# A change to a kernel

A Trainium2 kernel in Tile. Each change is traced through the code before it is run; then its result is given, and at the end why.

## The inputs

From the reference program:

~~~python
D_MODEL = 1024
BATCH = 1
SEQ = 256
DEPTH = 2
DEC_BATCH = 8
DEC_SEQ = 8
PAST_LEN = 2048
PAGE_SIZE = 128
MIX = D_MODEL
G_A = MIX // 4
G_B = MIX // 4
G_C = MIX // 4
G_D = MIX // 4
N_MIXERS = 4
HEAD_DIM = 64
A_HEADS = G_A // HEAD_DIM
CHUNK = 128
POOL_WINDOWS = (2, 4, 8, 16)
POOL_GROUPS = len(POOL_WINDOWS)
POOL_GDIM = G_B // POOL_GROUPS
POOL_BUF = max(POOL_WINDOWS) - 1
SCONV_W = 3
DCONV_W = 31
D_FF = 128 * ((8 * D_MODEL // 3 + 127) // 128)
N_ADA = 9
ALPHA = (2 * DEPTH) ** 0.25
BETA = (8 * DEPTH) ** -0.25
SPLIT_SIZES = (G_A, G_A, G_B, G_C, G_C, G_C, G_D, G_D)
IN_COLS = sum(SPLIT_SIZES)
SPLIT_POINTS = tuple(int(s) for s in np.cumsum(SPLIT_SIZES)[:-1])
kernel_name = "hymba_style_conv_pool_sgu_decoder_step"
_first_inputs = setup_inputs
_narrow_inputs = setup_inputs
~~~

The reference program's inputs, by name, type and shape:

~~~text
x_prompt: float32 [1, 256, 1024]
x_sample: float32 [8, 8, 1024]
state_pool: float32 [2, 8, 15, 256]
state_sconv: float32 [2, 8, 2, 256]
state_dconv: float32 [2, 8, 30, 256]
c_prompt: float32 [1, 1024]
c_sample: float32 [8, 1024]
ln_in_g: float32 [1024]
ln_in_b: float32 [1024]
w_ada: float32 [2, 1024, 9216]
b_ada: float32 [2, 9216]
ffn1_w_gate: float32 [2, 1024, 2816]
ffn1_w_up: float32 [2, 1024, 2816]
ffn1_w_down: float32 [2, 2816, 1024]
w_in: float32 [2, 1024, 2048]
sgu_ln_g: float32 [2, 256]
sgu_ln_b: float32 [2, 256]
sgu_w: float32 [2, 4, 128, 128]
sgu_b: float32 [2, 4, 128]
pool_w: float32 [2, 4, 64, 64]
pool_scale: float32 [2, 256]
sconv_w: float32 [2, 3, 256]
dconv_w: float32 [2, 31, 256]
dconv_b: float32 [2, 256]
conv_ln_g: float32 [2, 256]
conv_ln_b: float32 [2, 256]
out_norm_g: float32 [2, 1024]
w_out: float32 [2, 1024, 1024]
ffn2_w_gate: float32 [2, 1024, 2816]
ffn2_w_up: float32 [2, 1024, 2816]
ffn2_w_down: float32 [2, 2816, 1024]
post_ln_g: float32 [2, 3, 1024]
post_ln_b: float32 [2, 3, 1024]
~~~

## The kernel

This version passes the check below. Parts that the changes do not touch are left out, as marked.

~~~python
import numpy as np
import concourse.bass as bass
import concourse.tile as tile
from concourse import mybir
F32 = mybir.dt.float32
F32R = mybir.dt.float32r
AF = mybir.ActivationFunctionType
ALU = mybir.AluOpType
PSUM = bass.MemoryType.PSUM
P = 128
DM = 1024
NK = DM // P
L = 2
DFF = 2816
NF = DFF // P
NP_ = 256
# ... lines 17 to 19 left out
N = NP_ + NS
# ... lines 21 to 37 left out
LOOKAHEAD = 4
CH = 5
AHEAD = (2, 2, 4, 4, 7, 8, 10)
START = "aawaawaawaa"
FIRST = (4, 6, 7)
Z_PRE = (5, 6, 7, 7)
Z_POST = (5, 6, 6, 8)
ADA_LN = (4, 4, 4, 4, 4)
ADA_FFN = (12, 4, 8, 0)
ADA_IN = (8, 4)
ADA_OUT = (4, 4)
RUN = 2
# ... lines 50 to 67 stand in the diff
        nonlocal n
        cols[name] = (n, n + w)
        n += w
    add("ln_in_g", 8)
    add("ln_in_b", 8)
    for l in range(L):
        for i in range(3):
            add(f"pg{l}{i}", 8)
            add(f"pb{l}{i}", 8)
    for l in range(L):
        add(f"b_ada{l}", 72)
        add(f"ong{l}", 8)
        add(f"psc{l}", 2)
        add(f"dcb{l}", 2)
        add(f"clg{l}", 2)
        add(f"clb{l}", 2)
        add(f"scw{l}", 6)
        add(f"dcw{l}", 62)
# ... lines 86 to 89 left out
def ada_parts():
    order = [(0, part, q, 2) for q in (0, 2, 4, 6) for part in (0, 1)]
    for l in range(L):
        for part in range(9):
            if l == 0 and part < 2:
                continue
            order.append((l, part, 0, 8))
# ... lines 97 to 99 left out
for _i, _p in enumerate(ADA):
    _n = _p[3] // 2
    ADA_PIECES += [(_i, _j, _n) for _j in range(_n)]
def ada_schedule():
    at = {0: 8}
    def spread(lo, hi, n):
        runs = n // RUN
        assert n == runs * RUN
        for i in range(runs):
            u = lo + (i * (hi - lo)) // runs
            at[u] = at.get(u, 0) + RUN
    for l in range(L):
        b = l * U_LAYER
        for i, u in enumerate((0, U_IN, U_FFN2)):
# ... lines 114 to 121 left out
def ahead(u):
    return AHEAD[u] if u < len(AHEAD) else u + LOOKAHEAD + 1
class Stream:
    def __init__(self, kk):
        self.kk = kk
        self.total = L * U_LAYER
        self.at = ada_schedule()
        items, nsplit, na = [], 0, 0
        for c in START:
            if c == "a":
                items.append(("a", na))
                na += 1
            else:
                items.append(("w", nsplit // 2))
                nsplit += 2
        for u in range(self.total):
            for _ in range(self.at.get(u, 0) if u else 0):
                items.append(("a", na))
                na += 1
            while nsplit < min(ahead(u), self.total):
                if nsplit % 2 == 0:
                    items.append(("w", nsplit // 2))
                nsplit += 1
        self.items = items
        self.index = {it: i for i, it in enumerate(items)}
        self.left = [2 if it[0] == "w" else 1 for it in items]
        self.tiles = {}
# ... lines 149 to 151 left out
        self.nsplit = 0
# ... lines 153 to 155 left out
        self.hold = False
# ... lines 157 to 161 left out
    def pump(self):
        kk = self.kk
        while self.issued < len(self.items):
# ... lines 165 to 168 left out
            t = kk.raw.tile([P, 2048], F32, tag="raw", name=f"raw{i}")
            src = kk.io["w_main"][n] if kind == "w" else kk.io["w_ada"][n]
            kk.nc.sync.dma_start(t, src)
# ... lines 172 to 181 left out
    def split_hi(self, n):
        kk, out = self.kk, []
        while self.nsplit < min(n, self.total):
            s = self.nsplit
# ... lines 186 to 189 left out
            hi = kk.sp.tile([P, 1024], F32R, tag="whi", name=f"whi{s}")
            lo = kk.sp.tile([P, 1024], F32R, tag="wlo", name=f"wlo{s}")
            kk.nc.scalar.copy(hi, raw)
            self.units[s] = (hi, lo)
            out.append((it, raw, hi, lo))
            self.nsplit += 1
        return out
    def split_lo(self, todo):
        for it, raw, hi, lo in todo:
            self.kk.nc.vector.tensor_tensor(lo, raw, hi, op=ALU.subtract)
            self.done(it)
    def split_until(self, n):
        while self.nsplit < min(n, self.total):
            todo = self.split_hi(self.nsplit + 1)
            assert todo
            self.split_lo(todo)
    def open_budget(self, u=None):
        self.budget += 2 * self.at.pop(self.u + 1 if u is None else u, 0)
    def ada(self, n):
        for _ in range(min(n, self.budget)):
            self.kk.ada_mm(self.ada_next)
            self.ada_next += 1
            self.budget -= 1
    def next_unit(self):
        kk = self.kk
        if not self.defer:
            kk.ada_adv(3)
# ... lines 217 to 219 left out
        kk.ada_adv(1)
        self.u += 1
        todo = [] if self.hold else self.split_hi(ahead(self.u))
# ... lines 223 to 225 left out
        assert self.nsplit > self.u
        for _ in range(min(2, len(self.abg))):
            self.abg.pop(0)()
        self.cur = self.units.pop(self.u)
        self.pos = 0
    def flush_abg(self, n):
        for _ in range(min(n, len(self.abg))):
            self.abg.pop(0)()
    def tile(self, n=1):
        if self.pos == 8:
            self.next_unit()
        assert self.pos + n <= 8
        hi, lo = self.cur
        a, b = self.pos * P, (self.pos + n) * P
        self.pos += n
        return hi[:, a:b], lo[:, a:b]
def sam(ap):
    return ap.rearrange("p (b t) -> p b t", t=NT_S)
class Kern:
# ... lines 245 to 248 left out
        self.raw, self.sp, self.c, self.t, self.ps = pools
# ... lines 250 to 252 left out
        self.st = Stream(self)
    def T(self, name, dt=F32):
        return self.big.tile([P, N], dt, tag="h", name=name)
    def mm(self, name, w=N):
        return self.ps.tile([P, w], F32, tag="mm", bufs=6, name=name)
    def rn(self, name):
        return self.ps.tile([P, 332], F32, tag="rn", bufs=2, name=name)
# ... lines 260 to 264 left out
    def setup(self):
# ... lines 266 to 284 left out
        self.o256 = c.tile([P, P], F32, name="o256")
        nc.vector.memset(self.o256, 1.0 / 256)
        self.mhalf = c.tile([P, 3], F32, name="mhalf")
        nc.vector.memset(self.mhalf, -0.5)
        for l in range(L):
            a0 = PC[f"b_ada{l}"][0]
            v = self.par[:, a0:a0 + 72].rearrange("p (i s k) -> p i s k", s=3, k=8)[:, :, 1:3, :]
            nc.vector.tensor_scalar(v, v, 1.0, None, op0=ALU.add)
# ... lines 293 to 302 left out
        nc.vector.tensor_scalar(rs[:, 0:3], mv[:, :, 1], EPS, None, op0=ALU.add)
        nc.gpsimd.tensor_tensor(rs[:, 3:6], rs[:, 0:3], self.mhalf, op=ALU.pow)
        for b in range(3):
            n = P if b < 2 else NS
            nc.vector.tensor_scalar(xt[b][:n], xt[b][:n], mv[:n, b, 0:1], rs[:n, 3 + b:4 + b],
                                    op0=ALU.subtract, op1=ALU.mult)
        st = self.st
        st.open_budget(0)
        st.keep = 999
        zs = []
        pts = {}
        def turn(k):
            pt = pts[k] = self.mm(f"xtp{k}", 332)
            for b in range(3):
                n = P if b < 2 else NS
                nc.tensor.transpose(pt[:, b * P:b * P + n], xt[b][:n, k * P:(k + 1) * P], self.ident[:n, :n])
        def land(k):
            z = c.tile([P, N], F32, tag="res", bufs=8, name=f"x{k}")
            if k % 2:
                nc.scalar.copy(z, pts.pop(k)[:, 0:N])
            else:
                nc.vector.tensor_copy(z, pts.pop(k)[:, 0:N])
            zs.append(z)
# ... lines 326 to 338 left out
    def setup2(self):
        nc, c = self.nc, self.c
        self.apar = c.tile([P, PLN], F32, name="apar")
        nc.vector.tensor_scalar(self.apar, self.par[:, :PLN], ALPHA, None, op0=ALU.mult)
# ... lines 343 to 347 left out
        for h in (4, 2, 1):
            nc.vector.tensor_tensor(v[:, :, 0:h], v[:, :, 0:h], v[:, :, h:2 * h], op=ALU.add)
        w = self.apar.rearrange("p (g two k) -> p g two k", two=2, k=8)[:, :, 1, :]
        m = t.rearrange("p (g two k) -> p g two k", two=2, k=8)[:, :, 1, 0]
        nc.vector.tensor_tensor(w, w, self.cbc(m, 8), op=ALU.subtract)
    def layer_consts(self, l):
# ... lines 354 to 364 left out
        if l == 0:
            self.inv = c.tile([P, 2, 17], F32, name="inv")
            nc.sync.dma_start(self.inv, io["inv"])
# ... lines 368 to 371 left out
    def ada_mm(self, h):
# ... lines 373 to 375 left out
        nm = ADA[i][3]
        kn = NK // npc
        wt = self.st.get(("a", n)).rearrange("p (k c) -> p k c", k=kn)
        if (j, h) == (0, 0):
            if self.tight:
                self.ada_adv(3)
            self.ada_ps = self.rn(f"adp{n}") if nm == 2 else self.mm(f"adp{n}", 328)
        ps = self.ada_ps
# ... lines 384 to 389 left out
        else:
            w, k = nm * 32, kn * j + h
            for g in range(4):
                nc.tensor.matmul(ps[32 * g:32 * g + 32, 0:w], self.cs[:, k, :], wt[:, h, g * w:(g + 1) * w],
                                 start=(k == 0), stop=(k == NK - 1))
        if h:
            self.st.done(("a", n))
            if j == npc - 1:
                self.pend.append([i, ps, None, 0])
    def ada_adv(self, stage, frm=0):
        nc = self.nc
        for e in self.pend:
# ... lines 402 to 406 left out
            if s < frm:
                continue
# ... lines 409 to 417 left out
            if e[3] < 3 <= stage:
# ... lines 419 to 423 left out
                nc.vector.tensor_tensor(o, s_, b.unsqueeze(3).to_broadcast([P, nj, ng, 9]), op=ALU.add)
                e[3] = 3
                self.ada_done.add((l, part, m0))
        self.pend = [e for e in self.pend if e[3] < 3]
    def ada_step(self):
        for st in (3, 2, 1):
            self.ada_adv(st, st - 1)
    def modpars(self, l, i, gname, bname, ks):
        nc = self.nc
        k0, k1 = ks
# ... lines 434 to 436 left out
        if k0 == 0:
            self.A = self.t.tile([P, NK, 9], F32, tag="modA", bufs=2, name=f"A{l}{i}")
            self.B = self.t.tile([P, NK, 9], F32, tag="modB", bufs=2, name=f"B{l}{i}")
        s1 = self.t.tile([P, NK, 9], F32, tag="mods", bufs=1, name=f"s{l}{i}{k0}")
        sc = ada[:, (3 * i + 1) * 8 + k0:(3 * i + 1) * 8 + k1, :]
        sh = ada[:, 3 * i * 8 + k0:3 * i * 8 + k1, :]
        g = self.cbc(self.pc(gname)[:, k0:k1], 9)
        b = self.cbc(self.pc(bname)[:, k0:k1], 9)
        nc.vector.tensor_tensor(self.A[:, k0:k1], sc, g, op=ALU.mult)
        nc.vector.tensor_tensor(s1[:, :n], sc, b, op=ALU.mult)
        nc.vector.tensor_tensor(self.B[:, k0:k1], s1[:, :n], sh, op=ALU.add)
    def gate(self, l, i, half):
# ... lines 449 to 452 left out
        G = self.t.tile([P, NK, 9], F32, tag="G", bufs=1, name=f"G{l}{i}")
        self.nc.vector.tensor_scalar(G, src, 0.5, None, op0=ALU.mult)
        return G
    def stat(self, S, col, srcs, w):
        n = len(srcs)
        for j, (a, b) in enumerate(TOKB):
            for i, src in enumerate(srcs):
                self.nc.tensor.matmul(S[:, col + j:col + j + 1], src[:, a:b], w, start=(i == 0), stop=(i == n - 1))
    def acc_init(self, nm):
        self.nm = nm
        self.qlast = None
        self.accS = self.t.tile([P, N], F32, tag="accS", bufs=1, name="S" + nm)
        self.accQ = self.t.tile([P, N], F32, tag="accQ", bufs=1, name="Q" + nm)
    def square(self, src, nm):
        q = self.t.tile([P, N], F32, tag="sq", bufs=2, name="sq" + nm)
        self.nc.scalar.activation(q, src, AF.Square)
# ... lines 469 to 479 stand in the diff
            self.nc.vector.tensor_tensor(self.accS, s, d, op=ALU.add)
            self.nc.vector.tensor_tensor(self.accQ, self.accQ, q, op=ALU.add)
            self.qlast = None
    def ln_finish(self, zs, ahead_=PRESUB):
        nc, st, nm = self.nc, self.st, self.nm
        V = nc.vector.tensor_tensor
        dl = zs[NK - 1]
        st.open_budget()
        n = ahead(st.u)
        def split(k):
            st.split_lo(st.split_hi(min(st.nsplit + k, n)))
        q7 = self.square(dl, nm + "7")
        V(self.accS, self.accS, dl, op=ALU.add)
        V(self.accQ, self.accQ, q7, op=ALU.add)
        todo = st.split_hi(min(st.nsplit + 1, n))
        rt, nt = self.rn("rb" + nm), self.rn("nb" + nm)
        v = self.t.tile([P, 9], F32, tag="lnv", bufs=2, name="v" + nm)
        S, Q = nt[:, 320:323], rt[:, 320:323]
        st.ada(LN_ADA[0])
        self.stat(S, 0, [self.accS], self.k1024)
        nc.vector.tensor_copy(v[:, 0:3], S)
        V(v[:, 6:9], v[:, 0:3], v[:, 0:3], op=ALU.mult)
        self.stat(Q, 0, [self.accQ], self.k1024)
        V(v[:, 3:6], Q, v[:, 6:9], op=ALU.subtract)
        nc.vector.tensor_scalar(v[:, 3:6], v[:, 3:6], 0.0, EPS, op0=ALU.max, op1=ALU.add)
# ... lines 505 to 507 left out
        for k in range(ahead_):
            V(zs[k], zs[k], nt[:, 0:N], op=ALU.subtract)
# ... lines 510 to 517 left out
    def bcast(self, r, ps):
        for j, (o, a, b) in enumerate(((0, 0, 128), (128, 0, 128), (256, 64, 128))):
# ... lines 520 to 524 left out
    def z_pair(self, k0, lead=False):
        nc = self.nc
        ks = (k0, k0 + 1)
        V = nc.vector.tensor_tensor
        xs, his, los = {}, {}, []
        groups = [(k0,), (k0 + 1,)] if lead else [ks]
        for k in ks:
            xs[k] = self.c.tile([P, N], F32, tag="xf", bufs=3, name=f"xf{self.zn}{k}")
            his[k] = self.c.tile([P, N], F32R, tag="xhi", bufs=8, name=f"xhi{self.zn}{k}")
        for grp in groups:
            if self.rb_ is not None:
                for k in grp:
                    if k >= PRESUB:
                        V(self.zs[k], self.zs[k], self.mb_, op=ALU.subtract)
                for k in grp:
                    V(self.zs[k], self.zs[k], self.rb_, op=ALU.mult)
            for k in grp:
                V(sam(xs[k][:, NP_:N]), sam(self.zs[k][:, NP_:N]), self.cbc(self.A[:, k, 1:9], NT_S), op=ALU.mult)
            for k in grp:
                V(sam(xs[k][:, NP_:N]), sam(xs[k][:, NP_:N]), self.cbc(self.B[:, k, 1:9], NT_S), op=ALU.add)
            first = lead and grp[0] == k0
            for k in grp:
                for o in (his, xs) if first else (xs,):
                    nc.scalar.activation(o[k][:, 0:NP_], self.zs[k][:, 0:NP_], AF.Identity,
                                         scale=self.A[:, k, 0:1], bias=self.B[:, k, 0:1])
                    if first and o is his:
                        nc.scalar.copy(his[k][:, NP_:N], xs[k][:, NP_:N])
            if not first:
                for k in grp:
                    nc.scalar.copy(his[k], xs[k])
        for k in ks:
            lo = self.c.tile([P, N], F32R, tag="xlo", bufs=8, name=f"xlo{self.zn}{k}")
            self.xhi.append(his[k])
            self.xlo.append(lo)
            los.append((lo, xs[k], his[k]))
        return los
    def z_lo(self, los):
        for lo, x, hi in los:
            self.nc.vector.tensor_tensor(lo, x, hi, op=ALU.subtract)
    def residual(self, gname, bname):
        for k in range(NK):
            z = self.zs[k]
            g0, b0 = PC[gname][0] + k, PC[bname][0] + k
            self.st.abg.append(lambda z=z, g0=g0, b0=b0: self.nc.scalar.activation(
                z, z, AF.Identity, scale=self.apar[:, g0:g0 + 1], bias=self.apar[:, b0:b0 + 1]))
        return self.zs
    def acc3(self, ps, w, x, first, last):
        (hi, lo), (xh, xl) = w, x
        mm = self.nc.tensor.matmul
        mm(ps, hi, xh, start=first, stop=False)
        mm(ps, hi, xl, start=False, stop=False)
        mm(ps, lo, xh, start=False, stop=last)
    def kouter(self, x, banks, first, last, mid=None):
        mm = self.nc.tensor.matmul
        ws = [self.st.tile() for _ in banks]
        xh, xl = x
        for w, b in zip(ws, banks):
            mm(b, w[0], xh, start=first, stop=False)
            mm(b, w[1], xh, start=False, stop=False)
        if mid:
            mid()
        for w, b in zip(ws, banks):
# ... lines 587 to 593 stand in the diff
        banks = [self.mm(f"zc{nm}{i}") for i in range(n)]
        st.defer = st.hold = True
        u0 = st.u + 1
        for k in range(0, NK, 2):
            todo = st.split_hi(u0 + Z_PRE[k // 2])
            if k + 2 < NK:
                los = self.z_pair(k + 2)
                st.split_lo(todo)
                self.z_lo(los)
# ... lines 603 to 608 stand in the diff
                self.ada_adv(3)
            if k == 4 and mid:
                mid()
            self.kouter(self.xk(k + 1), banks, False, k + 2 == NK)
        st.hold = False
        return banks
    def zchunk0(self, nm, gb, todo, turn, land):
        st = self.st
        def quarter(q):
            self.modpars(0, 0, gb[0], gb[1], (2 * q, 2 * q + 2))
            self.z_lo(self.z_pair(2 * q, lead=True))
        st.defer = True
# ... lines 621 to 626 left out
        st.split_until(2)
        banks = [self.mm(f"zc{nm}{i}") for i in range(CH)]
# ... lines 629 to 631 left out
        for q in range(4):
            if q < 3:
                piece()
            self.kouter(self.xk(2 * q), banks, q == 0, False, piece if q < 3 else None)
# ... lines 636 to 638 left out
            self.kouter(self.xk(2 * q + 1), banks, False, q == 3)
# ... lines 640 to 642 left out
            if q < 3:
                st.split_until(FIRST[q])
        st.defer = False
        st.keep = 0
        return banks
    def proj(self, p):
        for k in range(NK):
            self.acc3(p, self.st.tile(), self.xk(k), k == 0, k == NK - 1)
        return p
    def ffn(self, nm, G, gb, mid, late, first):
        nc, st = self.nc, self.st
        hs = []
        with self.tc.tile_pool(name="h" + nm, bufs=2 * NF) as self.big:
            return self.ffn_body(nm, G, gb, mid, late, first, hs)
    def ffn_body(self, nm, G, gb, mid, late, first, hs):
        nc, st = self.nc, self.st
        def glu(m, pg, pu):
            sg = self.t.tile([P, N], F32, tag="sg", bufs=2, name=f"sg{nm}{m}")
            nc.scalar.activation(sg, pg, AF.Silu)
            nc.vector.tensor_tensor(sg, sg, pu, op=ALU.mult)
            hi = self.T(f"hh{nm}{m}", F32R)
            lo = self.T(f"hl{nm}{m}", F32R)
            nc.scalar.copy(hi, sg)
            nc.vector.tensor_tensor(lo, sg, hi, op=ALU.subtract)
            hs.append((hi, lo))
        if first:
            b = self.zchunk0(nm, gb, *first)
            self.setup2()
        else:
            b = self.zchunk(nm, CH)
# ... lines 673 to 675 left out
        for m in range(2, NF):
            if m == 2:
                pg = b[4]
            else:
                pg = self.proj(self.mm(f"g{nm}{m}"))
            glu(m, pg, self.proj(self.mm(f"u{nm}{m}")))
        mid()
        self.acc_init(nm)
        for m in range(NK):
            po = self.mm(f"o{nm}{m}")
            if m == 1:
                self.ada_adv(3)
                Gt = G()
                self.evac(p0, Gt, xs[0], 0)
                self.acc_add(0, xs[0])
            for k in range(NF):
                if m == NK - 1 and k == NF // 2:
                    late()
                self.acc3(po, st.tile(), hs[k], k == 0, k == NF - 1)
            if m == 0:
                p0 = po
                continue
            self.evac(po, Gt, xs[m], m)
            if m < NK - 1:
                self.acc_add(m, xs[m])
        return xs
    def evac(self, po, G, d, m):
        nc = self.nc
        t = self.t.tile([P, N], F32, tag="sg", bufs=2, name=f"evs{self.nm}{m}")
        if m == NK - 1:
            self.flush_q()
            nc.vector.tensor_tensor(sam(t[:, NP_:N]), sam(po[:, NP_:N]), self.cbc(G[:, m, 1:9], NT_S), op=ALU.mult)
            nc.vector.scalar_tensor_tensor(d[:, 0:NP_], po[:, 0:NP_], G[:, m, 0:1], d[:, 0:NP_],
                                           op0=ALU.mult, op1=ALU.add)
            nc.vector.tensor_tensor(d[:, NP_:N], d[:, NP_:N], t[:, NP_:N], op=ALU.add)
            return
        nc.vector.tensor_tensor(sam(t[:, NP_:N]), sam(po[:, NP_:N]), self.cbc(G[:, m, 1:9], NT_S), op=ALU.mult)
        nc.scalar.activation(t[:, 0:NP_], po[:, 0:NP_], AF.Copy, scale=G[:, m, 0:1])
        self.flush_q()
        nc.vector.tensor_tensor(d, d, t, op=ALU.add)
    def rms_sq(self, nm, ys):
        out = []
        for j in range(2):
            q = self.mp.tile([P, N], F32, tag="rsq", bufs=4, name=f"sqrm{nm}{j}")
            self.nc.scalar.activation(q, ys[j], AF.Square)
            out.append(q)
        return out
    def rms_mul(self, l, grp, ys, rb):
        ong = self.pc(f"ong{l}")
        for j in range(2):
            kk = grp * 2 + j
            self.nc.vector.scalar_tensor_tensor(ys[j], ys[j], ong[:, kk:kk + 1], rb[:, 0:N], op0=ALU.mult, op1=ALU.mult)
    def rms_hi(self, l, grp, ys):
        res = []
        for j in range(2):
            if self.win_left:
                hi = self.mp.tile([P, N], F32R, tag="mhi", bufs=4, name=f"mh{l}{grp}{j}")
                lo = self.mp.tile([P, N], F32R, tag="mlo", bufs=4, name=f"ml{l}{grp}{j}")
            else:
                hi = self.c.tile([P, N], F32R, tag="xhi", bufs=8, name=f"mh{l}{grp}{j}")
                lo = self.c.tile([P, N], F32R, tag="xlo", bufs=8, name=f"ml{l}{grp}{j}")
            self.nc.scalar.copy(hi, ys[j])
            res.append((hi, lo))
        return res
    def rms_lo(self, ys, res):
        for j in range(2):
            self.nc.vector.tensor_tensor(res[j][1], ys[j], res[j][0], op=ALU.subtract)
    def mixers(self, l, gb, G, late):
        with self.tc.tile_pool(name=f"mix{l}", bufs=1) as self.mp:
            return self.mix_body(l, gb, G, late)
    def mix_body(self, l, gb, G, late):
        nc, st, io, tp, mp = self.nc, self.st, self.io, self.t, self.mp
        nm = f"m{l}"
        par = self.par
        outs = []
        V = nc.vector
        def Y(name):
            return mp.tile([P, N], F32, tag="y", bufs=8, name=name)
        eD, cD, eB, eBs, eC, eCs = [], [], [], [], [], []
        for j in range(2):
            a = mp.tile([P, 286], F32, name=f"eD{l}{j}")
            b = mp.tile([P, 40, 38], F32, tag="cD", bufs=2, name=f"cD{l}{j}")
            nc.gpsimd.memset(a[:, 0:30], 0.0)
            nc.sync.dma_start(b[:, 32:40, 0:30], io["pre_d"][:, l, j])
            eD.append(a)
            cD.append(b)
        for j in range(2):
            for lst, lss, w, nme in ((eB, eBs, 15, "b"), (eC, eCs, 2, "c")):
                a = mp.tile([P, w + NP_], F32, name=f"e{nme}{l}{j}")
                b = mp.tile([P, NB, w + 8], F32, name=f"es{nme}{l}{j}")
                nc.gpsimd.memset(a[:, 0:w], 0.0)
                nc.sync.dma_start(b[:, :, 0:w], io["pre_" + nme][:, l, j])
                lst.append(a)
                lss.append(b)
# ... lines 770 to 788 stand in the diff
            nc.scalar.activation(aD[j].rearrange("p (c t) -> p c t", t=8), cD[j][:, :, 0:8], AF.Identity,
                                 scale=par[:, w0 + j:w0 + j + 1], bias=par[:, b0 + j:b0 + j + 1])
            outs.append((io["o_dp"][l, j], eD[j][:, 256:286]))
            nc.scalar.dma_start(io["o_ds"][l, j], cD[j][:, 32:40, 8:38])
        def dtap(i, j):
# ... lines 794 to 800 stand in the diff
            while taps and self.credit > 0.0:
# ... lines 802 to 814 stand in the diff
            sp = [mp.tile([P, 271], F32, tag="sp", bufs=2, name=f"s{i}p{l}{j}") for i in range(2)]
            ss = [mp.tile([P, NB, 23], F32, tag="ss", bufs=2, name=f"s{i}s{l}{j}") for i in range(2)]
            cp, cs_, sh = e, es, 1
            for g in range(2 * j + 2):
# ... lines 819 to 836 stand in the diff
                nc.tensor.matmul(pb, self.pw[:, jj, :], pl[jj], start=True, stop=True)
                yb = pl[jj]
                a = PC[f"psc{l}"][0] + jj
                nc.scalar.activation(yb, pb, AF.Copy, scale=par[:, a:a + 1])
                yB.append(yb)
        vb = []
        mv = tp.tile([P, 3, 2], F32, tag="mv", bufs=1, name=f"mv{l}")
        rv = tp.tile([P, 9], F32, tag="rv", bufs=1, name=f"rva{l}")
        def value():
            pv = [self.mm(f"pv{l}{b}", 256) for b in range(3)]
            for k in range(NK):
                hi, lo = st.tile(2)
                for b, (s, e) in enumerate(TOKB):
                    f, la = k == 0, k == NK - 1
                    nc.tensor.matmul(pv[b], self.xhi[k][:, s:e], hi, start=f, stop=False)
                    nc.tensor.matmul(pv[b], self.xhi[k][:, s:e], lo, start=False, stop=False)
                    nc.tensor.matmul(pv[b], self.xlo[k][:, s:e], hi, start=False, stop=la)
            for b in range(3):
                v = mp.tile([P, 256], F32, name=f"v{l}{b}")
                nc.scalar.activation(v, pv[b], AF.Gelu)
                vb.append(v)
        def up(j):
            pu = self.proj(self.mm(f"u{l}{j}"))
            g = Y(f"gu{l}{j}")
            nc.scalar.activation(g, pu, AF.Gelu)
            gu.append(g)
        def v_stat():
            for b in range(3):
                bs = tp.tile([P, 6], F32, tag="bs", bufs=3, name=f"bs{l}{b}")
                V.bn_stats(bs, vb[b])
                V.bn_aggr(mv[:, b, :], bs)
            V.tensor_scalar(rv[:, 0:3], mv[:, :, 1], EPS, None, op0=ALU.add)
            nc.gpsimd.tensor_tensor(rv[:, 3:6], rv[:, 0:3], self.mhalf, op=ALU.pow)
        def v_norm():
            V.scalar_tensor_tensor(rv[:, 6:9], mv[:, :, 0], -1.0, rv[:, 3:6], op0=ALU.mult, op1=ALU.mult)
            for b in range(3):
                nc.scalar.activation(vb[b], vb[b], AF.Identity, scale=rv[:, 3 + b:4 + b], bias=rv[:, 6 + b:7 + b])
        def v_gain():
            for i, op in ((0, ALU.mult), (1, ALU.add)):
                for b in range(3):
                    V.tensor_tensor(vb[b], vb[b], self.sgln[:, i, :], op=op)
            outs.append((io["o_vp"][l], vb[1]))
            outs.append((io["o_vs"][l], vb[2][64:128, :]))
        pts = []
# ... lines 881 to 892 stand in the diff
        def spatial_gate():
            for jj, pt in enumerate(pts):
                y = tp.tile([P, N], F32, tag="sg", bufs=2, name=f"yA{l}{jj}")
                bP = self.sgb[:, jj, :].unsqueeze(1).to_broadcast([P, 2, P])
                bS = self.sgb[:, jj, 0:8].unsqueeze(1).to_broadcast([P, 8, 8])
                V.tensor_tensor(y[:, 0:NP_].rearrange("p (c t) -> p c t", c=2),
                                pt[:, 0:NP_].rearrange("p (c t) -> p c t", c=2), bP, op=ALU.add)
                V.tensor_tensor(sam(y[:, NP_:N]), sam(pt[:, NP_:N]), bS, op=ALU.add)
                V.tensor_tensor(gu[jj], gu[jj], y, op=ALU.mult)
                yA.append(gu[jj])
        s0 = PC[f"scw{l}"][0]
        gcs, phc, pgb = [], [], []
        def cgin(j):
            pgc = self.proj(self.mm(f"gc{l}{j}"))
            g = tp.tile([P, N], F32, tag="sg", bufs=2, name=f"gcs{l}{j}")
            nc.scalar.copy(g, pgc)
            gcs.append(g)
        def chin(j):
            phc.append(self.proj(self.mm(f"hc{l}{j}")))
        def cbin(j):
            p = self.proj(self.mm(f"gb{l}{j}"))
            g = Y(f"gbs{l}{j}")
            nc.scalar.copy(g, p)
            pgb.append(g)
        def cconv(j):
            e, es = eC[j], eCs[j]
            V.tensor_tensor(e[:, 2:258], phc[j][:, 0:NP_], gcs[j][:, 0:NP_], op=ALU.mult)
            V.tensor_tensor(es[:, :, 2:10], sam(phc[j][:, NP_:N]), sam(gcs[j][:, NP_:N]), op=ALU.mult)
            outs.append((io["o_cp"][l, j], e[:, 256:258]))
            outs.append((io["o_cs"][l, j], es[:, :, 8:10]))
            y = Y(f"yC{l}{j}")
            yC.append(y)
            wv = par[:, s0 + j:s0 + j + 1]
            nc.scalar.activation(y[:, 0:NP_], e[:, 0:NP_], AF.Copy, scale=wv)
            nc.scalar.activation(sam(y[:, NP_:N]), es[:, :, 0:8], AF.Copy, scale=wv)
        def ctaps(j):
            e, es, y = eC[j], eCs[j], yC[j]
            for i in (1, 2):
                wv = par[:, s0 + 2 * i + j:s0 + 2 * i + j + 1]
                for o, s in ((y[:, 0:NP_], e[:, i:i + NP_]), (sam(y[:, NP_:N]), es[:, :, i:i + 8])):
# ... lines 933 to 941 stand in the diff
        ys = {0: yA, 1: yB, 2: yC, 3: aD, 4: aD}
        def mx(k):
# ... lines 944 to 963 stand in the diff
        def pw_(grp):
            v = rv_[grp] = tp.tile([P, 6], F32, tag="rmv", bufs=4, name=f"rv{l}{grp}")
            V.tensor_scalar(v[:, 0:3], rr[grp][:, 320:323], EPS if grp == 4 else EPS_RMS, None, op0=ALU.add)
            nc.gpsimd.tensor_tensor(v[:, 3:6], v[:, 0:3], self.mhalf, op=ALU.pow)
        def bc(grp):
            self.bcast(rv_[grp][:, 3:6], rr[grp])
        def mul(grp):
            self.rms_mul(l, grp, ys[grp], rr[grp])
        def hi(grp):
            mix[grp] = self.rms_hi(l, grp, ys[grp])
        def lo(grp):
            self.rms_lo(ys[grp], mix[grp])
        def norm(_):
            for j in range(2):
                V.tensor_tensor(aD[j], aD[j], rr[4][:, 0:N], op=ALU.mult)
        def swish(_):
            for j in range(2):
                g0, b0 = PC[f"clg{l}"][0] + j, PC[f"clb{l}"][0] + j
                nc.scalar.activation(aD[j], aD[j], AF.Silu, scale=par[:, g0:g0 + 1], bias=par[:, b0:b0 + 1])
        def ada(n):
            for _ in range(n):
                self.ada_step()
                st.ada(1)
        def win(fn):
            def go(arg):
# ... lines 989 to 1003 stand in the diff
               "pool": pool, "poolmm": lambda _: pool_mm(), "sgu": lambda _: spatial(),
               "sgate": lambda _: spatial_gate(), "ko": ko, "ada": ada, "step": lambda _: self.ada_step()}
        for nme, arg in MIX_OPS:
            ops[nme](arg)
            self.credit -= DVE_COST.get(nme, 0.0)
        st.ada(999)
        self.tight = False
        st.keep = 0
        self.ada_adv(3)
        Gt = G()
        self.acc_init(nm)
        st.flush_abg(99)
        st.hook = None
        st.hold = True
        def split(n):
            st.split_until(min(st.nsplit + n, ahead(st.u) + 1))
# ... lines 1020 to 1027 stand in the diff
            if m < NK - 1:
                self.acc_add(m, xs[m])
            if i == 2:
                for dst, src in outs:
                    nc.sync.dma_start(dst, src)
        mix.clear()
        st.hold = False
        return xs
    def run(self):
        nc = self.nc
        xs, *rest = self.setup()
        gname, bname = "ln_in_g", "ln_in_b"
        for l in range(L):
            def late(l=l, i=1):
                self.ada_adv(3)
                if i < 3:
                    self.modpars(l, i, f"pg{l}{i - 1}", f"pb{l}{i - 1}", (0, NK))
                elif l + 1 < L:
                    self.modpars(l + 1, 0, f"pg{l}2", f"pb{l}2", (0, NK))
# ... lines 1047 to 1061 left out
        for i, d in enumerate(xs):
            nc.vector.tensor_tensor(d, d, rb, op=ALU.mult)
            g, b = (self.par[:, PC[n][0] + i:PC[n][0] + i + 1] for n in (gname, bname))
            if i == NK - 1:
                nc.vector.tensor_scalar(d, d, g, b, op0=ALU.mult, op1=ALU.add)
# ... lines 1067 to 1069 left out
            if i + 4 < NK:
                nc.vector.tensor_tensor(xs[i + 4], xs[i + 4], mb, op=ALU.subtract)
def tile_trunk(tc, io):
    with tc.tile_pool(name="raw", bufs=RAW_BUFS) as raw, \
         tc.tile_pool(name="sp", bufs=SPLIT_BUFS) as sp, \
         tc.tile_pool(name="c", bufs=1) as c, \
         tc.tile_pool(name="t", bufs=1) as t, \
         tc.tile_pool(name="ps", bufs=1, space=PSUM) as ps:
# ... lines 1078 to 1081 left out
    return w.reshape(k // P, P, m // P, P).transpose(0, 2, 1, 3)
def _ffn_tiles(wg, wu, wd, ch):
    g, u, d = _tiles(wg), _tiles(wu), _tiles(wd)
    out = []
    head = [(w, m) for m in range(3) for w in (g, u)]
    for k in range(NK):
        out += [w[k, m] for w, m in head[:ch]]
    for w, m in head[ch:] + [(w, m) for m in range(3, NF) for w in (g, u)]:
        out += [w[k, m] for k in range(NK)]
    for m in range(NK):
        out += [d[k, m] for k in range(NF)]
    return out
# ... lines 1094 to 1101 stand in the diff
            for k in range(NK):
# ... lines 1103 to 1111 stand in the diff
    io = {}
    x = np.concatenate([a["x_prompt"].reshape(NP_, DM), a["x_sample"].reshape(NS, DM)], 0)
    io["x"] = x
    ct = np.zeros((P, NK, 32), f32)
    cc = np.concatenate([a["c_prompt"], a["c_sample"]], 0)
    ct[:, :, :9] = cc.T.reshape(NK, P, 9).transpose(1, 0, 2)
    io["cT"] = ct
    tiles = []
    for l in range(L):
        tiles += _ffn_tiles(a["ffn1_w_gate"][l], a["ffn1_w_up"][l], a["ffn1_w_down"][l], CH)
        tiles += _mix_tiles(a["w_in"][l], a["w_out"][l])
        tiles += _ffn_tiles(a["ffn2_w_gate"][l], a["ffn2_w_up"][l], a["ffn2_w_down"][l], CH)
    n = len(tiles) // 16
    wm = np.empty((n, P, 16, P), f32)
    for i, t in enumerate(tiles):
# ... lines 1127 to 1129 left out
    for i, (p, j, n) in enumerate(ADA_PIECES):
        l, part, m0, nm = ADA[p]
        kn, c0 = NK // n, part * DM + m0 * P
# ... lines 1133 to 1161 left out
    inv = np.zeros((P, 2, 17), f32)
    pos = np.arange(17)
    for g, w in enumerate(WIN):
        inv[64 * (g % 2):64 * (g % 2) + 64, g // 2] = (1.0 / np.minimum(w, pos + 1)).astype(f32)
    io["inv"] = inv
# ... lines 1167 to 1185 left out
_OUTS = {
    "yT": (P, NK, N),
# ... lines 1188 to 1196 left out
def kernel(**inputs):
# ... lines 1198 to 1202 left out
    for name, v in arrays.items():
        io[name] = nc.dram_tensor("in_" + name, v.shape, mybir.dt.from_np(v.dtype), kind="ExternalInput").ap()
    for name, s in _OUTS.items():
        io[name] = nc.dram_tensor("out_" + name, s, F32, kind="ExternalOutput").ap()
# ... lines 1207 to 1215 left out
    return (
        np.ascontiguousarray(y[:NP_]).reshape(1, NP_, DM),
        np.ascontiguousarray(y[NP_:]).reshape(NB, NT_S, DM),
# ... lines 1219 to 1224 left out
~~~

## The check

Each version is built for the chip and then run in the instruction-level simulator with its race detector on. The run must end, and the outputs must be finite and agree with the reference within bounds. A version can fail by a data race, a semaphore race, a deadlock, NaN or inf, wrong values, a read of memory that it has not written, or a refusal by the build. The simulator fills memory that was never written with NaN and refuses most reads of bytes that still belong to an earlier tile. Tile gives a tile its slot at its first write; tiles of one tag take their slots in the order in which the code first writes them, while other ready work may be reordered; a deadlock over slots is found when the kernel is built.

## Change 1, to the kernel above

~~~diff
--- before.py
+++ after.py
@@ -50,18 +50,22 @@
 LN_ADA = (3, 2, 3)
 PRESUB = 3
 WO_ORDER = (0, 1, 3, 2, 6, 5, 4, 7)
-WO_GROUPS = (2, 1, 3, 0)
-TAIL_SPLIT = (1, (0, 0, 0, 0, 2, 1, 0, 0))
+WO_GROUPS = (2, 3, 1, 0)
+CHO = 4
+TAIL_SPLIT = (1, (0, 1, 0, 0, 1, 1, 1, 0))
 MIX_SEQ = """
-    pool0 hc0 xb1 up0 val vstat up1 gc0 gb0 vnorm cconv0 gc1 hc1 gb1 mean cconv1 sub sq4 ada6 ctaps0 ctaps1 cgate0
-    cgate1 stat4 pow4 vgain ada2 sq2 bc4 norm swish stat2 sq3 sgu pow2 pool1 ada2 stat3 bc2 pow3 poolmm mul2 hi2
-    sq1 sgate bc3 lo2 sq0 ada2 stat1 mul3 hi3 pow1 ko0 stat0 lo3 pow0 bc1 mul1 ko1 hi1 lo1 step step bc0 mul0 hi0
-    ada18 ko2 lo0 ko3 ko4 ko5
+    gc0 hc0 pool0 gb0 cconv0 gc1 hc1 ctaps0 gb1 cconv1 ctaps1 xb1 cgate0 cgate1 sq2 val qa2 stat2 pow2 up0 bc2 mul2 hi2
+    lo2 vstat up1 vnorm ko0 t99 ko1 mean p2 sub sq4 p3 ada4 qa4 stat4 p2 pow4 p4 ada4 bc4 step p9 norm swish poolmm
+    step vgain sq3 step sgu qa3 stat3 sq1 pow3 sgate bc3 mul3 hi3 qa1 stat1 lo3 pow1 sq0 ko2 bc1 mul1 hi1 qa0 lo1 stat0 ko3
+    pow0 w ko4 bc0 mul0 hi0 w ko5 lo0 w
 """.split()
+MIX_HEAD = (12, 13, 14, 15, 4)
+MIX_LAST = [(k, m) for k in (4, 5) for m in range(4)] + [(k, m) for ms in ((0, 2), (1, 3)) for m in ms for k in (6, 7)] \
+    + [(k, 4) for k in range(4, 8)]
 MIX_OPS = [(w.rstrip("0123456789"), int("0" + w.lstrip("abcdefghijklmnopqrstuvwxyz"))) for w in MIX_SEQ]
 PE_UNIT, PE_ADA, DVE_SPLIT, DVE_TAP = 3.3, 0.99, 1.15, 0.465
 DVE_COST = {"pool": 3.5, "vstat": 1.3, "vnorm": 0.1, "cconv": 0.5, "ctaps": 1.2, "cgate": 0.4, "vgain": 2.0, "sgate": 1.0,
-            "mul": 0.9, "lo": 0.8, "sub": 0.8, "norm": 0.8}
+            "mul": 0.9, "lo": 0.8, "sub": 0.8, "norm": 0.8, "qa": 0.4}
 def _pcols():
     cols, n = {}, 0
     def add(name, w):
@@ -469,11 +473,12 @@
         return q
     def acc_add(self, m, d):
         if m == 0:
-            self.d0 = d
+            self.d0, self.first = d, True
             self.nc.scalar.activation(self.accQ, d, AF.Square)
             return
         self.flush_q()
-        self.qlast = (self.d0 if m == 1 else self.accS, d, self.square(d, f"{self.nm}{m}"))
+        self.qlast = (self.d0 if self.first else self.accS, d, self.square(d, f"{self.nm}{m}"))
+        self.first = False
     def flush_q(self):
         if self.qlast is not None:
             s, d, q = self.qlast
@@ -587,7 +592,7 @@
             mm(b, w[0], xl, start=False, stop=last)
     def xk(self, k):
         return self.xhi[k], self.xlo[k]
-    def zchunk(self, nm, n, mid=None):
+    def zchunk(self, nm, n, mid=None, last=None):
         st = self.st
         self.z_lo(self.z_pair(0, lead=True))
         self.ada_adv(1)
@@ -603,6 +608,13 @@
             else:
                 st.split_lo(todo)
             st.split_until(u0 + Z_POST[k // 2])
+            if last and k >= 4:
+                if k == 4 and mid:
+                    mid()
+                cut = next(i for i, (kk, _) in enumerate(last) if kk > 5)
+                for kk, m in last[:cut] if k == 4 else last[cut:]:
+                    self.acc3(banks[m], st.tile(), self.xk(kk), False, kk == NK - 1)
+                continue
             self.kouter(self.xk(k), banks, k == 0, False)
             if k == 2:
                 st.defer = False
@@ -770,19 +782,16 @@
         def sig_table():
             t = mp.tile([P, 1], F32, name=f"sgt{l}")
             nc.scalar.activation(t, self.mhalf[:, 0:1], AF.Sigmoid)
-        banks = self.zchunk(nm, CH, sig_table)
+        banks = self.zchunk(nm, CH, sig_table, MIX_LAST)
         ga, gg = banks[0:2], banks[2:4]
         w0 = PC[f"dcw{l}"][0]
         b0 = PC[f"dcb{l}"][0]
         aD = [mp.tile([P, N], F32, name=f"aD{l}{j}") for j in range(2)]
-        sgs = []
-        for j in range(2):
+        def dgate(j):
             sg = tp.tile([P, N], F32, tag="sg", bufs=2, name=f"sgm{l}{j}")
             nc.scalar.activation(sg, gg[j], AF.Sigmoid)
-            sgs.append(sg)
-        for j in range(2):
-            V.tensor_tensor(eD[j][:, 30:286], ga[j][:, 0:NP_], sgs[j][:, 0:NP_], op=ALU.mult)
-            V.tensor_tensor(cD[j][:, 32:40, 30:38], sam(ga[j][:, NP_:N]), sam(sgs[j][:, NP_:N]), op=ALU.mult)
+            V.tensor_tensor(eD[j][:, 30:286], ga[j][:, 0:NP_], sg[:, 0:NP_], op=ALU.mult)
+            V.tensor_tensor(cD[j][:, 32:40, 30:38], sam(ga[j][:, NP_:N]), sam(sg[:, NP_:N]), op=ALU.mult)
         def dtap0(j):
             halo = bass.AP(tensor=eD[j].tensor, offset=eD[j].offset, ap=[eD[j].ap[0], [8, 32], [1, 38]])
             nc.scalar.copy(cD[j][:, 0:32, :], halo)
@@ -794,7 +803,8 @@
             o = aD[j].rearrange("p (c t) -> p c t", t=8)
             wv = par[:, w0 + 2 * i + j:w0 + 2 * i + j + 1]
             return lambda: V.scalar_tensor_tensor(o, cD[j][:, :, i:i + 8], wv, o, op0=ALU.mult, op1=ALU.add)
-        taps = [dtap(i, j) for i in range(1, 31) for j in range(2)]
+        taps = [dtap(i, 0) for i in range(1, 5)] + [dtap(i + 4 * (1 - j), j) for i in range(1, 27) for j in range(2)]
+        taps += [dtap(i, 1) for i in range(27, 31)]
         self.credit = 1.5
         def hook(u, nada):
             self.credit = min(self.credit, 1.0) + PE_UNIT + PE_ADA * nada - DVE_SPLIT
@@ -802,13 +812,17 @@
                 taps.pop(0)()
                 self.credit -= DVE_TAP
         st.hook = hook
+        def taps_(n):
+            for _ in range(min(n, len(taps))):
+                taps.pop(0)()
+                self.credit -= DVE_TAP
         def bcopy(j, px):
             nc.scalar.copy(eB[j][:, 15:271], px[:, 0:NP_])
             nc.scalar.copy(eBs[j][:, :, 15:23], sam(px[:, NP_:N]))
             outs.append((io["o_bp"][l, j], eB[j][:, 256:271]))
             outs.append((io["o_bs"][l, j], eBs[j][:, :, 8:23]))
         yA, yB, yC, pl, gu, mix, vs = [], [], [], [], [], {}, {}
-        def pool(j):
+        def pool_steps(j):
             e, es = eB[j], eBs[j]
             o = Y(f"pl{l}{j}")
             pl.append(o)
@@ -819,18 +833,27 @@
                 np_, nss = sp[g % 2], ss[g % 2]
                 lo = sh * 2 - 1
                 p0 = 0 if g < 2 * j + 1 else 64
-                V.tensor_tensor(np_[p0:P, lo:271], cp[p0:P, lo:271], cp[p0:P, lo - sh:271 - sh], op=ALU.add)
-                V.tensor_tensor(nss[p0:P, :, lo:23], cs_[p0:P, :, lo:23], cs_[p0:P, :, lo - sh:23 - sh], op=ALU.add)
+                yield V.tensor_tensor(np_[p0:P, lo:271], cp[p0:P, lo:271], cp[p0:P, lo - sh:271 - sh], op=ALU.add)
+                yield V.tensor_tensor(nss[p0:P, :, lo:23], cs_[p0:P, :, lo:23], cs_[p0:P, :, lo - sh:23 - sh], op=ALU.add)
                 if g // 2 == j:
                     q = slice(64 * (g % 2), 64 * (g % 2) + 64)
-                    V.tensor_tensor(o[q, 0:16], np_[q, 15:31], self.inv[q, j, 0:16], op=ALU.mult)
-                    V.scalar_tensor_tensor(o[q, 16:NP_], np_[q, 31:271], self.inv[q, j, 16:17], e[q, 31:271],
-                                           op0=ALU.mult, op1=ALU.subtract)
-                    V.scalar_tensor_tensor(sam(o[q, NP_:N]), nss[q, :, 15:23], self.inv[q, j, 16:17],
-                                           es[q, :, 15:23], op0=ALU.mult, op1=ALU.subtract)
+                    yield V.tensor_tensor(o[q, 0:16], np_[q, 15:31], self.inv[q, j, 0:16], op=ALU.mult)
+                    yield V.scalar_tensor_tensor(o[q, 16:NP_], np_[q, 31:271], self.inv[q, j, 16:17], e[q, 31:271],
+                                                 op0=ALU.mult, op1=ALU.subtract)
+                    yield V.scalar_tensor_tensor(sam(o[q, NP_:N]), nss[q, :, 15:23], self.inv[q, j, 16:17],
+                                                 es[q, :, 15:23], op0=ALU.mult, op1=ALU.subtract)
                 cp, cs_ = np_, nss
                 sh *= 2
-            V.tensor_tensor(o[:, 0:16], o[:, 0:16], e[:, 15:31], op=ALU.subtract)
+            yield V.tensor_tensor(o[:, 0:16], o[:, 0:16], e[:, 15:31], op=ALU.subtract)
+        def pool(j):
+            for _ in pool_steps(j):
+                pass
+        pool1 = []
+        def pool_part(n):
+            if not pool1:
+                pool1.append(pool_steps(1))
+            for _ in range(n):
+                next(pool1[0], None)
         def pool_mm():
             for jj in range(2):
                 pb = self.mm(f"pb{l}{jj}")
@@ -881,12 +904,12 @@
         def spatial():
             for jj in range(2):
                 pt = self.mm(f"pm{l}{jj}")
-                for hh in range(2):
-                    h = 2 * jj + hh
-                    o = pt[64 * hh:64 * hh + 64]
-                    for cc in range(2):
+                hs = [(2 * jj + hh, pt[64 * hh:64 * hh + 64]) for hh in range(2)]
+                for cc in range(2):
+                    for h, o in hs:
                         nc.tensor.matmul(o[:, cc * P:(cc + 1) * P], vb[cc][:, h * 64:(h + 1) * 64],
                                          self.wsT[:, h, :], start=True, stop=True)
+                for h, o in hs:
                     nc.tensor.matmul(o[:, NP_:N], vb[2][64:128, h * 64:(h + 1) * 64],
                                      self.wsS[64:128, h, :], start=True, stop=True)
                 pts.append(pt)
@@ -933,9 +956,13 @@
                     V.scalar_tensor_tensor(o, s, wv, o, op0=ALU.mult, op1=ALU.add)
         def cgate(j):
             V.tensor_tensor(yC[j], yC[j], pgb[j], op=ALU.mult)
+        dgate(0)
+        dtap0(0)
+        taps_(4)
+        dgate(1)
+        dtap0(1)
         bcopy(0, banks[4])
-        dtap0(0)
-        dtap0(1)
+        self.credit = 1.5
         xs = self.residual(*gb)
         self.win_left = 10
         banks, rr, rv_, qs = [], {}, {}, {}
@@ -944,20 +971,25 @@
             return mix[WO_GROUPS[k // 2]][k % 2]
         def ko(k):
             if k == 0:
-                banks.extend(self.mm(f"wo{l}{m}") for m in range(CH))
+                banks.extend(self.mm(f"wo{l}{m}") for m in range(CHO))
                 self.tight = True
             self.kouter(mx(k), banks, k == 0, False)
         def mean(_):
             while taps:
                 taps.pop(0)()
             rr[5] = self.rn(f"cmn{l}")
-            for j in range(2):
-                nc.tensor.matmul(rr[5][:, 0:N], self.o256, aD[j], start=(j == 0), stop=(j == 1))
+            s = mp.tile([P, N], F32, tag="rsq", bufs=4, name=f"sD{l}")
+            V.tensor_tensor(s, aD[0], aD[1], op=ALU.add)
+            nc.tensor.matmul(rr[5][:, 0:N], self.o256, s, start=True, stop=True)
         def sub(_):
             for j in range(2):
                 V.tensor_tensor(aD[j], aD[j], rr[5][:, 0:N], op=ALU.subtract)
         def sq(grp):
             qs[grp] = self.rms_sq(f"{l}{grp}", ys[grp])
+        def qa(grp):
+            a, b = qs[grp]
+            V.tensor_tensor(a, a, b, op=ALU.add)
+            qs[grp] = [a]
         def stat(grp):
             rr[grp] = self.rn(f"rr{l}{grp}")
             self.stat(rr[grp][:, 320:323], 0, qs[grp], self.o256[:, 0:1])
@@ -989,15 +1021,14 @@
                 fn(arg)
                 self.win_left -= 1
                 if not self.win_left:
+                    st.hold = True
                     self.xhi, self.xlo = [], []
                     st.open_budget()
                     st.keep = 999
             return go
-        def taps_(n):
-            for _ in range(min(n, len(taps))):
-                taps.pop(0)()
-                self.credit -= DVE_TAP
-        ops = {"xb": win(lambda _: bcopy(1, self.proj(self.mm(f"xb{l}1")))), "val": win(lambda _: value()), "up": win(up),
+        def ahead_one(_):
+            st.split_until(min(st.nsplit + 1, ahead(st.u) + 1))
+        ops = {"w": ahead_one, "p": pool_part, "qa": qa, "xb": win(lambda _: bcopy(1, self.proj(self.mm(f"xb{l}1")))), "val": win(lambda _: value()), "up": win(up),
                "gc": win(cgin), "hc": win(chin), "gb": win(cbin), "vstat": lambda _: v_stat(),
                "vnorm": lambda _: v_norm(), "cconv": cconv, "t": taps_, "mean": mean, "sub": sub, "sq": sq, "stat": stat, "pow": pw_, "bc": bc, "mul": mul, "hi": hi, "lo": lo,
                "norm": norm, "swish": swish, "ctaps": ctaps, "cgate": cgate, "vgain": lambda _: v_gain(),
@@ -1020,8 +1051,8 @@
         split(TAIL_SPLIT[0])
         late()
         for i, m in enumerate(WO_ORDER):
-            po = banks[m] if m < CH else self.mm(f"wo{l}{m}")
-            for k in range(6 if m < CH else 0, NK):
+            po = banks[m] if m < CHO else self.mm(f"wo{l}{m}")
+            for k in range(6 if m < CHO else 0, NK):
                 self.acc3(po, st.tile(), mx(k), k == 0, k == NK - 1)
             split(TAIL_SPLIT[1][i])
             self.evac(po, Gt, xs[m], m)
@@ -1094,8 +1125,9 @@
 def _mix_tiles(wi, wo):
     i, o = _tiles(wi), _tiles(wo)
     out = []
-    for k in range(NK):
-        out += [i[k, m] for m in (12, 13, 14, 15, 4)]
+    for k in range(4):
+        out += [i[k, m] for m in MIX_HEAD]
+    out += [i[k, MIX_HEAD[m]] for k, m in MIX_LAST]
     at = {"xb": 4, "val": 2, "up": 0, "gc": 8, "hc": 10, "gb": 6}
     for nme, j in MIX_OPS:
         if nme in at:
@@ -1103,9 +1135,9 @@
                 out += [i[k, at[nme] + q] for q in ((0, 1) if nme == "val" else (j,))]
     ks = [2 * g + j for g in WO_GROUPS for j in range(2)]
     for k in ks[:6]:
-        out += [o[k, m] for m in range(CH)]
+        out += [o[k, m] for m in range(CHO)]
     for m in WO_ORDER:
-        out += [o[k, m] for k in (ks[6:] if m < CH else ks)]
+        out += [o[k, m] for k in (ks[6:] if m < CHO else ks)]
     return out
 def _layout(a):
     f32 = np.float32
~~~

### Trace

1. Hunks in order.
 - Constants: `WO_GROUPS` reordered, `CHO = 4`, new `TAIL_SPLIT`, `MIX_SEQ`, `MIX_HEAD`, `MIX_LAST`, and a `qa` cost.
 - `acc_add`: flag `first` replaces `m == 1`.
 - `zchunk`: the last four k steps follow `MIX_LAST`, via `acc3`.
 - `dgate(j)`: tag `sg`, writes eD/cD. `taps` reordered; `taps_` moved.
 - `pool` becomes a generator; `p` steps it.
 - `spatial`: matmul order.
 - Start order before `residual`; `banks` of `CHO`; `mean` adds tile `sD` (tag `rsq`); `qa` sums squares.
 - `go` sets `st.hold`; op `w` splits ahead.
 - Tail and `_mix_tiles` use `CHO` and `MIX_LAST`.

2. Does the weight stream still match its consumption? In `zchunk`, k=0 and k=2 each call `kouter` twice over 5 banks: 20 tiles, the same as `for k in range(4)` in `_mix_tiles`. `cut` is the first entry with kk > 5, index 8. So k=4 takes (4,0..3),(5,0..3), and k=6 takes (6,0),(7,0),(6,2),(7,2),(6,1),(7,1),(6,3),(7,3),(4,4)..(7,4). The total is 40, and the layout line `i[k, MIX_HEAD[m]] for k, m in MIX_LAST` gives the same order. Each bank gets start at k=0 and stop at kk=7 exactly once. `xk(5)` comes from `z_pair(4)`, issued at k=2; `xk(7)` from `z_pair(6)`, issued before the k=4 matmuls. The `continue` skips only code for k=2, the repeated `mid` and the two `kouter` calls.

3. The projections: ten `win` words (gc, hc, gb, up twice each, xb1, val), 9·8+16 = 88 tiles, laid out by the same `MIX_OPS`. 40+88 = 128 tiles, 16 units. The output part has 6·4 + 4·2 + 4·8 = 64 tiles, 8 units; host and kernel both use `m < CHO`. `ks` and `mx(k)` both derive from `WO_GROUPS` (2,3,1,0).

4. Could `st.hold` starve `assert self.nsplit > self.u`? Units relative to the mixer: at unit 15 `ahead` is 20. ko0/ko1 use unit 16, ko2/ko3 17, ko4/ko5 18. The three `w` words raise nsplit to 21, 22, 23, under their caps. Tail `split(1)` gives 24. m=0,1,3,2 use unit 19, with a split to 25 after i=1. Then m=6,5,4,7 use 20..23, with splits to 26, 27, 28. The assertion holds throughout. Most units held: 19..24, six. The old tail also reached six: 30 tiles consumed left unit 19 open, and its `split(1)` made 25. The final 28 equals `ahead(23)`, the old final value too.

5. Each read against its writer. Group 2: ctaps, cgate, sq2, qa2, stat2, pow2, bc2, mul2, hi2, lo2, all before ko0. Group 3: norm, swish, sq3, ..., lo3 before ko2. Group 1: poolmm, sq1, ..., lo1 before ko4. Group 0: sgate, sq0, ..., lo0 before the tail. vnorm follows vstat, and vgain precedes sgu. `qs[grp] = [a]` feeds `stat` a one-element list, giving one start/stop matmul per column with the same sum.

6. Does the pool generator finish before `poolmm`? For j=1, g runs 0..3: 8 adds, 6 further yields for g=2,3, and 1 at the end: 15. The `p` words ask for 2+3+2+4+9 = 20, and `next(..., None)` absorbs the surplus. eB[1] is filled by `xb1` before the first `p`. All 15 ops are issued, so pl[1] is whole.

7. The taps: j=0 gets 1..4 then 5..30; j=1 gets 1..26 then 27..30; 60 in all, none doubled. `taps_(4)` pops only j=0 taps, after `dtap0(0)` built cD[0] and aD[0]. The pops of j=1 follow `dtap0(1)`. t99 and `mean` empty the list before `sD` is formed. `sD` is fp32 SBUF on VectorE, then one matmul with 1/256: the same mean up to rounding.

8. Slots. Tag `y`: pl 2, gbs 2, yC 2, gu 2 = 8 of 8. `rsq`: the sq pairs for 2, 4, 3, 1, 0 each start after the previous `stat`, and `sD` lies between; at most 3 are live of 4. `sg`: gcs0 is consumed by cconv0 before gc1. `rn`: the group users rr2, rr5, rr4, rr3, rr1, rr0 do not overlap one another, leaving one slot free.

9. hi2 now runs with `win_left` = 1, so it takes `mhi`/`mlo`, tags that the old sequence never reached (hi2 came after the last win op). Does the mix pool grow too large? Bytes per partition: eD 2304, cD 12160, eB 2176, its sample tiles 1472, eC 2112, its sample tiles 640, y 10240, sgt 32, aD 2560, sp 2176, ss 1472, v 3072, rsq 5120: 45536. Adding 8·1280 = 10240 gives 55776. The ffn pool, opened and closed in the same way, already needs 44·1280 = 56320. That peak is not exceeded.

10. PSUM tag `mm`, 6 slots. The five z banks are all read by dgate and `bcopy(0)` before gc0. cconv holds at most one hc; val holds 3. From ko0, 4 stay held; poolmm adds one at a time; sgu adds 2 until sgate: exactly 6. Could an ada tile hold a seventh? A full part is 4 pieces of two `ada_mm`, 8 calls. ada4+ada4 makes 8, and three `step` words stand before sgu, walking the stages 1, 2, 3. `st.keep = 999` is set at the last win op. The budget lines of `next_unit` and `ada_schedule` are left out, so part alignment is not shown; a part left half open here is the remaining danger. The counts in multiples of 4 (`ADA_OUT = (4, 4)`) favour alignment. In the tail, 4 banks are looser than the old 5.

11. `spatial` reorders single start/stop matmuls to disjoint columns or partitions. By the Trainium skill's page "PSUM — Partial Sum Buffer", `first_mm` clears bits, not data, so finished regions survive. The matmuls on rows 64..127 still follow full-row ones into that bank, as in the old order within each head.

12. `acc_add`: m=0 sets first, and WO_ORDER's second entry is 1, so `d0` is used once, then accS. In the ffn the same. `flush_q` writes accS before it is read.

13. Weighing: the stream order, splits, generator and bytes all close. The riskiest new access is sgu's second `pt` in the sixth PSUM slot. It is covered by the ada4/ada4 and three `step` words before sgu, with part of the schedule unseen. The forecast is a pass.

Verdict before the run: it passes the check (chance of passing: 82 in 100).

### Result

The version passed the check.

## Why change 1 passed

A near version deadlocked:

~~~text
DeadlockException: Deadlock detected!
Tile pm01_3931 (needed by I-3932, InstMatmult from kernel.py::909) is waiting for a slot of tag 'mm' of pool 'ps' (bufs=6); all of that tag's slots are held by adp32_3838, pm00_3924, wo00_3782, wo01_3783, wo02_3784, wo03_3785.
Tile raw85_4060 (needed by I-4061, InstDMACopy from kernel.py::175) is waiting for a slot of tag 'raw' of pool 'raw' (bufs=6); all of that tag's slots are held by raw79_3632, raw80_3750, raw81_3847, raw82_3857, raw83_3881, raw84_3891.
If the tiles on a line above must be live at the same time, raise bufs= for their tag or give some of them another tag.
  line 1238, in kernel: with tile.TileContext(nc) as tc:
~~~

From that version to this one:

~~~diff
--- before.py
+++ after.py
@@ -57,5 +57,5 @@
     gc0 hc0 pool0 gb0 cconv0 gc1 hc1 ctaps0 gb1 cconv1 ctaps1 xb1 cgate0 cgate1 sq2 val qa2 stat2 pow2 up0 bc2 mul2 hi2
     lo2 vstat up1 vnorm ko0 t99 ko1 mean p2 sub sq4 p3 ada4 qa4 stat4 p2 pow4 p4 ada4 bc4 step p9 norm swish poolmm
-    vgain sq3 step sgu qa3 stat3 sq1 pow3 sgate bc3 mul3 hi3 qa1 stat1 lo3 pow1 sq0 ko2 bc1 mul1 hi1 qa0 lo1 stat0 ko3
+    step vgain sq3 step sgu qa3 stat3 sq1 pow3 sgate bc3 mul3 hi3 qa1 stat1 lo3 pow1 sq0 ko2 bc1 mul1 hi1 qa0 lo1 stat0 ko3
     pow0 w ko4 bc0 mul0 hi0 w ko5 lo0 w
 """.split()
@@ -474,9 +474,10 @@
     def acc_add(self, m, d):
         if m == 0:
-            self.d0 = d
+            self.d0, self.first = d, True
             self.nc.scalar.activation(self.accQ, d, AF.Square)
             return
         self.flush_q()
-        self.qlast = (self.d0 if m == 1 else self.accS, d, self.square(d, f"{self.nm}{m}"))
+        self.qlast = (self.d0 if self.first else self.accS, d, self.square(d, f"{self.nm}{m}"))
+        self.first = False
     def flush_q(self):
         if self.qlast is not None:
~~~

The tightest place is PSUM tag `mm` (`bufs=6`) at `sgu`. From `ko0` on, `banks.extend(... for m in range(CHO))` holds four slots. `spatial` then takes two, which are read only at `sgate`, so no ada tile may still be live.

`ada4 ... ada4` makes the 8 calls of one full part. `ada_step` goes through `(3, 2, 1)` with `frm = st - 1`, so each call moves a pending part by one stage, and stage 3 needs three calls. This version has three `step` words between the second `ada4` and `sgu`.

The near version lacks the one before `vgain`, which leaves the part at stage 2. Its message lists `adp32`, `pm00` and `wo00` to `wo03` as holders while `pm01` waits. The call that would finish `adp32` comes later in this hand-ordered code than `sgate`, which waits on VectorE for `pm01`: a cycle. That `adp32` is held until stage 3 is read from the message, since the stage bodies are left out. The `raw85` line is likely a knock-on: weights behind the stalled matmuls are not consumed.

The `self.first` edit is inert here, because `WO_ORDER` starts 0, 1 and the ffn also calls `acc_add` with 0, then 1. The deciding rule, six slots with each held until its last use, comes from the code and the message.

On a chip. No chip run of this version is shown, and a pass in the simulator leaves that open.

The trace in hindsight. The forecast was right. Step 10 decided it: 4 output banks plus 2 `pt` tiles is "exactly 6", with the ada tile retired by the three `step` words.

Recounted: 40 + 88 + 64 tiles, 15 pool steps against 20 asked, 60 taps, and 45536 + 10240 = 55776 bytes against 56320. 

Step 10 rested on a guess about part alignment. The result settles that no half-open part blocks `sgu`. `adp32` also fits the piece count: 8 pieces of `nm == 2`, then 4 per part, so 32 = 8 + 6·4 starts a part.

To carry over. When a hand-ordered schedule fills a PSUM tag to its last slot, count the stage-advancing calls between the last matmul of any staged tile and the allocation that needs its slot; one call too few is a build-time deadlock if the call that frees the slot stands, on its engine, behind work that needs the new tile.
